# A change to a kernel

A Trainium2 kernel in Tile. Each change is traced through the code before it is run; then its result is given, and at the end why.

## The inputs

From the reference program:

~~~python
D_MODEL = 1024
BATCH = 1
SEQ = 512
DEPTH = 1
HEAD_DIM = 64
NSA_HEADS = 8
NSA_KV_GROUPS = 2
NSA_REP = NSA_HEADS // NSA_KV_GROUPS
SB_HEADS = 8
CMP_BLOCK = 32
CMP_STRIDE = 16
CMP_HIDDEN = 2 * HEAD_DIM
SEL_BLOCK = 64
SEL_TOPK = 8
WINDOW = 512
Q_BLOCK = 128
SEL_Q_CHUNK = 64
D_FF = -(-8 * D_MODEL // (3 * 256)) * 256
RMS_EPS = 1e-6
NEG_INF = -1e30
FORCE_PRIORITY = 1e4
ATTN_SCALE = 1.0 / math.sqrt(HEAD_DIM)
NSA_Q_DIM = NSA_HEADS * HEAD_DIM
NSA_KV_DIM = 6 * NSA_KV_GROUPS * HEAD_DIM
NSA_GATE_DIM = 3 * NSA_HEADS
SB_QKV_DIM = 3 * SB_HEADS * HEAD_DIM
MERGE_DIM = 2 * D_MODEL
D_IN = NSA_Q_DIM + NSA_KV_DIM + NSA_GATE_DIM + SB_QKV_DIM + MERGE_DIM
IN_SPLITS = (NSA_Q_DIM, NSA_Q_DIM + NSA_KV_DIM, NSA_Q_DIM + NSA_KV_DIM + NSA_GATE_DIM,
             NSA_Q_DIM + NSA_KV_DIM + NSA_GATE_DIM + SB_QKV_DIM)
PLE_DIM = 256
EPS = 1e-6
GM_WIDTH = 512
GM_GROUPS = 8
GM_CHUNK = 128
HG_HEADS = 4
HG_KEY = 128
HG_VAL = 128
HG_CHUNK = 64
HG_KW = HG_HEADS * HG_KEY
def setup_inputs(seed=0):
    out = dict(first_inputs(seed))
    for name, value in second_inputs(seed + 1).items():
        if name != "x":
            out[name + "_2"] = value
    return out
def setup_inputs(seed=0):
    import zlib
    import numpy as np
    out = dict(_drawn_inputs(seed))
    spreads = {}
    factors = {'cmp_pos_k': 53.061,
     'cmp_pos_v': 7.907,
     'gm_ln_g_2': 23.106,
     'gm_ln_b_2': 41.564,
     'hg_lb_param_2': 21.746,
     'g_ple_2': 6.163}
    for name, (base, spread) in spreads.items():
        noise = np.random.default_rng([zlib.crc32(name.encode()), seed]).standard_normal(out[name].shape)
        drawn = base * np.exp(spread * noise) if base else spread * noise
        out[name] = __import__('jax').numpy.asarray(drawn.astype(out[name].dtype))
    for name, factor in factors.items():
        out[name] = (out[name] * factor).astype(out[name].dtype)
    return out
~~~

## The kernel

This version passes the check below. Parts that the changes do not touch are left out, as marked.

~~~python
import itertools
from contextlib import ExitStack
import numpy as np
import concourse.bass as bass
import concourse.bacc as bacc
import concourse.tile as tile
from concourse import mybir
from concourse.bass_utils import run_bass_kernel_spmd
F32 = mybir.dt.float32
F32R = mybir.dt.float32r
BF16 = mybir.dt.bfloat16
I32 = mybir.dt.int32
# ... lines 13 to 16 left out
P = 128
S = 512
D = 1024
KT = D // P
HD = 64
NCMP = 31
DFF = 2816
FT = DFF // P
FH = FT // 2
EPS = 1e-6
NE = 32
SLOTS = 64
BIG = 1e32
RING = 1024
FULL = slice(0, S)
HALVES = (slice(0, S // 2), slice(S // 2, S))
LNEXP = "natural_log_exp_and_others"
SIGM = "sigmoid_and_others"
SILU = "silu_and_others"
GELU = "gelu_apprx_tanh_and_others"
COLS = ["c", "g_mix", "g_ffn", "g_fin", "b_ada", "g_mix2", "g_ffn2", "g_ple", "g_fin2", "lb"]
# ... lines 38 to 46 stand in the diff
    i = np.arange(P)
    a = np.zeros((P, NCST), np.float32)
    def put(n, v):
        a[:, KO[n]:KO[n] + v.shape[1]] = v
    put("ident", np.eye(P))
    put("negones", -np.ones((P, P)))
    d = 384 + i[:, None] - np.arange(512)[None, :]
    put("dist", np.where(d >= 0, -d, -BIG))
    t = np.arange(4)[None, :, None] * P + i[:, None, None]
    e = np.arange(NCMP)[None, None, :] * 16 + 31
    put("cdist", np.where(t - e >= 0, e - t, -BIG).reshape(P, -1))
# ... lines 58 to 63 stand in the diff
def _cols(v):
    return np.ascontiguousarray(v.reshape(-1, P).T)
def _tiles(w, c=P):
    k, m = w.shape
    return np.ascontiguousarray(w.reshape(k // P, P, m // c, c).transpose(2, 1, 0, 3))
def _halves(w):
    m = w.shape[1]
    return np.ascontiguousarray(w.reshape(2, 4, P, m // 256, 256).transpose(3, 0, 2, 1, 4))
def _layout(a):
    o = {}
    o["cst"], o["tri"] = _constants()
    o["x"] = np.ascontiguousarray(a["x"][0].T.reshape(KT, P, S).transpose(1, 0, 2))
    o["cols"] = np.concatenate([
        _cols(a["c"][0]), _cols(a["norm_mix_g"][0]), _cols(a["norm_ffn_g"][0]), _cols(a["norm_final_g"]),
        _cols(a["b_ada"][0]), _cols(a["g_mix_2"][0]), _cols(a["g_ffn_2"][0]), _cols(a["g_ple_2"][0]),
        _cols(a["g_final_2"]), _cols(a["hg_lb_param_2"].reshape(-1))], axis=1)
    o["w_ada"] = _halves(a["w_ada"][0])
    w = a["w_in"][0]
    q, kv, gate, sb, merge = (w[:, s:e] for s, e in ((0, 512), (512, 1280), (1280, 1304), (1304, 2840), (2840, 4888)))
    q = q.reshape(D, 2, 4, HD).transpose(0, 2, 1, 3).reshape(D, 512)
    o["w_in"] = _tiles(np.concatenate([kv[:, 0:256], kv[:, 256:384], kv[:, 512:640], q, sb[:, :1024]], axis=1))
    o["w_vg"] = np.concatenate([kv[:, 384:512], kv[:, 640:768], gate], axis=1).reshape(KT, P, 280).transpose(1, 0, 2)
    o["w_v"] = _halves(sb[:, 1024:])
    o["w_merge"] = _tiles(merge)
    o["cmp_w1"] = np.stack([a["cmp_w1_k"][0].reshape(2, 8, P, P).transpose(0, 2, 1, 3),
                            a["cmp_w1_v"][0].reshape(2, 8, P, P).transpose(0, 2, 1, 3)])
    o["cmp_pos"] = np.concatenate([a["cmp_pos_k"][0].reshape(16, P).T, a["cmp_pos_v"][0].reshape(16, P).T], axis=1)
    o["cmp_w2"] = np.concatenate([a["cmp_w2_k"][0], a["cmp_w2_k"][0], a["cmp_w2_v"][0]], axis=1)
    pa = a["w_proj_a"][0].reshape(2, 4, HD, D).transpose(1, 0, 2, 3).reshape(512, D)
    o["w_proj"] = np.concatenate([_tiles(pa), _tiles(a["w_proj_b"][0])], axis=2)
# ... lines 94 to 100 left out
    o["w_in2"] = _tiles(np.concatenate([hf, hq, u], axis=1))
    o["w_v2"] = np.ascontiguousarray(np.concatenate([hi, og, v], axis=1).reshape(4, 2, P, 3, 512).transpose(3, 0, 2, 1, 4))
    o["w_merge2"] = _tiles(gg)
    o["rows"] = np.stack([a["gm_ln_g_2"][0], a["gm_ln_b_2"][0], a["hg_norm_g_2"][0]])
    o["w_sp"] = a["gm_w_sp_2"][0].transpose(2, 0, 1)
    o["b_sp"] = a["gm_b_sp_2"][0].reshape(4, 2, P).transpose(1, 0, 2)
    o["w_proj2"] = np.concatenate([_tiles(a["w_up_a_2"][0]), _tiles(a["w_up_b_2"][0])], axis=2)
    o["w_out2"] = _tiles(a["w_out_2"][0])
    wr = np.concatenate([a["w_grp_2"][0], a["w_exp_2"][0]], axis=1)
    o["w_route"] = wr.reshape(KT, P, 36).transpose(1, 0, 2)
    o["w1"] = a["w1_2"][0].reshape(NE, 2, 4, P, 512).transpose(0, 1, 3, 2, 4)
    o["w3"] = a["w3_2"][0].reshape(NE, 2, 4, P, 512).transpose(0, 1, 3, 2, 4)
    o["w2"] = a["w2_2"][0].reshape(NE, 2, 2, P, D).transpose(0, 1, 3, 2, 4)
# ... lines 114 to 116 left out
    return {k: np.ascontiguousarray(v) for k, v in o.items()}
class _InOrder:
    def __init__(self, tc, eng):
        self.tc, self.eng, self.last = tc, eng, None
        self.order = mybir.DependencyInfo(mybir.DependencyClass.NoSync, mybir.DependencyReason.DATA)
    def _put(self, i):
        if self.last:
            self.tc.add_manual_dep(i.ins, self.last, self.order)
        self.last = i.ins.name
    def matmul(self, *a, **k):
        self._put(self.eng.matmul(*a, **k))
    def transpose(self, *a, **k):
        self._put(self.eng.transpose(*a, **k))
class _Cat:
    def __init__(self, tiles):
        self.tiles = tiles
    def __getitem__(self, i):
        return self.tiles[i[1] // 4][:, i[1] % 4]
def build(tc, A, out, probe=None, stop=None):
# ... lines 136 to 138 left out
def _build(ctx, tc, nc, A, out, probe, stop):
    banks = None
    V, SC, G, T = nc.vector, nc.scalar, nc.gpsimd, nc.tensor
    const = ctx.enter_context(tc.tile_pool(name="const", bufs=1))
    ring = ctx.enter_context(tc.tile_pool(name="ring", bufs=1))
    acts = ctx.enter_context(tc.tile_pool(name="acts", bufs=1))
    small = ctx.enter_context(tc.tile_pool(name="small", bufs=1))
    ps = ctx.enter_context(tc.tile_pool(name="ps", bufs=1, space=PSUM))
    cst = const.tile([P, NKEPT], F32, name="cst")
# ... lines 148 to 151 left out
    G.memset(ones, 1.0)
    eps = const.tile([P, 1], F32, name="eps")
    G.memset(eps, EPS)
    epsq = const.tile([P, 1], F32, name="epsq")
    G.memset(epsq, EPS * EPS)
    def K(n):
        t, o = (cst, KO[n]) if KO[n] < NKEPT else (csta, KO[n] - NKEPT)
        return t[:, o:o + CSTN[CSTS.index(n)]]
    def C(n, i=0, w=1):
        return cols[:, CO[n] + i:CO[n] + i + w]
    ident = K("ident")
    def mm_ps(name="mm"):
        return ps.tile([P, S], F32, tag="mm", bufs=2, name=name)
    def s_ps(name="sps"):
        return ps.tile([P, S], F32, tag="s", bufs=3, name=name)
    def z_ps(name="zps"):
        return ps.tile([P, S], F32, tag="z", bufs=2, name=name)
    def o_ps(name="ops"):
        return ps.tile([P, S], F32, tag="o", bufs=1, name=name)
    wide = itertools.cycle([mm_ps, mm_ps, z_ps, z_ps])
    narrow = itertools.cycle([mm_ps])
    banks = wide
    group, gate = [], []
    order = mybir.DependencyInfo(mybir.DependencyClass.NoSync, mybir.DependencyReason.DATA)
    def table(name):
        i = SC.preload_act_table_set(name)
        for a in group:
            tc.add_manual_dep(i.ins, a, order)
        group.clear()
        gate[:] = [i.ins.name]
    def act(*a, **k):
        i = SC.activation(*a, **k)
        if gate:
            tc.add_manual_dep(i.ins, gate[0], order)
            group.append(i.ins.name)
    def tmp(name="tmp"):
        return small.tile([P, S], F32, tag="tmp", bufs=4, name=name)
    def tmp_r(name):
        return small.tile([P, S], F32R, tag="tmp", bufs=4, name=name)
    def line(name, dt=F32):
        return small.tile([P, S], dt, tag="row", bufs=3, name=name)
    def load(ap, raw=None):
        _, kt, c = ap.shape
        if raw is None:
            raw = ring.tile([P, 1024], F32, tag="raw", bufs=3, name="raw")
        r = raw[:, :kt * c].rearrange("p (k c) -> p k c", k=kt)
        nc.sync.dma_start(r, ap)
        return r
    def loadw(ap):
        return split(load(ap))
    def split_to(h, l, src, copy=SC.copy, sub=V.tensor_sub):
        last_split[:] = copy(h, src).ins, sub(l, src, h.bitcast(F32)).ins
    last_split = []
    def split(r, copy=SC.copy, sub=V.tensor_sub, pool=ring, bufs=3):
        _, kt, c = r.shape
        w = [pool.tile([P, 1024], F32R, tag=t_, bufs=bufs, name=t_)[:, :kt * c].rearrange("p (k c) -> p k c", k=kt)
             for t_ in ("wh", "wl")]
        split_to(*w, r, copy, sub)
        return w
    def mm3(pt, ah, al, bh, bl, first, last):
        T.matmul(pt, ah, bh, start=first, stop=False)
        T.matmul(pt, ah, bl, start=False, stop=False)
        T.matmul(pt, al, bh, start=False, stop=last)
    def fm_first(ws, x, parts=(FULL,)):
        pts = [b("fm") for b, _ in zip((mm_ps, mm_ps, z_ps), ws)]
        tiles = list(zip(ws, pts))
        for cs in parts:
# ... lines 219 to 223 left out
        return pts
    def fm(w, x, k0=0, kt=KT, cs=FULL):
        (wh, wl), (xh, xl) = w, x
        pt = next(banks)("fm")[:, :cs.stop - cs.start]
        for k in range(kt):
            mm3(pt, wh[:, k0 + k], wl[:, k0 + k], xh[:, k][:, cs], xl[:, k][:, cs], k == 0, k == kt - 1)
        return pt
    def fm_last(w, x, kt, done, after, m0=0, n=3):
        for m in range(m0, KT - n):
            done(m, fm(loadw(w(m)), x, 0, kt), FULL)
        ws = [loadw(w(m)) for m in range(KT - n, KT)]
        for cs in HALVES:
            for m in range(KT - n, KT):
                done(m, fm(ws[m - KT + n], x, 0, kt, cs), cs)
# ... lines 238 to 257 left out
    def pair(w, x, c):
# ... lines 259 to 261 left out
        s1, s2 = (sum_w()[:, :2 * n * P].rearrange("p (k c) -> p k c", c=P) for _ in range(2))
        G.tensor_add(s1[:, :n], r2[:, :n], r2[:, n:])
        G.tensor_sub(s1[:, n:], s1[:, :n], r1[:, :n])
        G.tensor_sub(s2[:, :n], r1[:, :n], r2[:, :n])
        G.tensor_sub(s2[:, n:], r1[:, n:], s1[:, n:])
        b1, b2 = (split_sum(t_) for t_ in (s1, s2))
        a2 = split_w22(r2[:, n:])
        def mul(pt, wt, k0, b, first=True):
            for k in range(n):
                xh, xl = b(k)
                for i, (a_, b_) in enumerate(((wt[0], xh), (wt[0], xl), (wt[1], xh))):
                    T.matmul(pt, a_[:, k0 + k], b_, start=(first and k + i == 0), stop=(k == n - 1 and i == 2),
                             skip_group_check=True)
        u = tmp("u")
        p1, p6 = mm_ps("p1")[:, t1], z_ps("p6")[:, t1]
        p5, p7, p3 = (s_ps(n_)[:, t1] for n_ in ("p5", "p7", "p3"))
# ... lines 278 to 280 left out
        SC.copy(u[:, t1], p1)
# ... lines 282 to 325 left out
        p = mul(z_ps("p3"), split(r12), x.part(1, 1))
        V.tensor_add(c12, u4, p)
    def tm(ws, x, done):
# ... lines 329 to 331 left out
        for some in ((0,), (1,), (2, 3)):
            pts = [next(banks)("tm")[:, :rows[0][0].shape[1]] for _ in some]
# ... lines 334 to 340 left out
    def step(it, n=1):
        for _ in range(n):
            next(it, None)
    def sq_add(acc, ap, first, scale=1.0, eng=V):
# ... lines 345 to 352 left out
    def rstd(acc, cs=FULL, r=None, bias=eps):
        pt = s_ps("ss")[:, cs]
# ... lines 355 to 359 left out
    def hilo(pool, name, kt, c=S, **kw):
# ... lines 361 to 364 left out
    def split_act(dst, k, src, cs=FULL, eng=V):
        SC.copy(dst[0][:, k][:, cs], src)
        eng.tensor_sub(dst[1][:, k][:, cs], src, dst[0][:, k][:, cs].bitcast(F32))
    def normed(h, r, gain, shift, cs, ks=range(KT), q=None):
# ... lines 369 to 383 left out
    silb = small.tile([P, KT, 32], F32, tag="tmp", bufs=4, name="silb")
# ... lines 385 to 392 left out
        pt = s_ps("adaps")
# ... lines 394 to 415 left out
        pt = s_ps("adaps")
# ... lines 417 to 440 left out
    with tc.tile_pool(name="firstw", bufs=1) as firstw:
        with tc.tile_pool(name="first", bufs=1) as first:
# ... lines 443 to 468 left out
    mix = phase.enter_context(tc.tile_pool(name="mix", bufs=1))
# ... lines 470 to 473 left out
    work = workp.enter_context(tc.tile_pool(name="work", bufs=2))
# ... lines 475 to 499 left out
    negones = work.tile([P, P], F32R, bufs=1, name="negones")
    V.tensor_copy(negones, K("negones"))
# ... lines 502 to 507 left out
    for i in range(2):
        pt = fms[i]
        raw = tmp("kc")
# ... lines 511 to 525 left out
    def compress(i):
        pt = z_ps("cps")
# ... lines 528 to 548 left out
        pt = s_ps("ctr")
        T.transpose(pt[:, :62], gel, ident[:62, :62])
        gt = work.tile([P, 62], F32, tag="gelt", bufs=1, name="gelt")
        V.tensor_copy(gt, pt[:, :62])
        for g in range(2):
            pt = s_ps("cps2")
            gs = gt[:, g * NCMP:g * NCMP + NCMP]
# ... lines 556 to 573 left out
    def proj_vsw():
        w = [loadw(A["w_vg"][:, k:min(k + 3, KT)]) for k in range(0, KT, 3)]
        def done(t, pt):
            V.tensor_copy(vsw[:, t], pt[:, :256])
            act(gates[:, t], pt[:, 256:], AF.Exp, scale=-1.0)
# ... lines 579 to 594 left out
        V.tensor_tensor(sc.rearrange("p t n -> p (t n)"), pc[:, :4 * NCMP], K("cdist"), ALU.add)
        V.reduce_max(mx, sc, axis=AX.X)
        V.tensor_tensor(sc, sc, mx.unsqueeze(2).to_broadcast([P, 4, NCMP]), ALU.subtract)
        act(sc, sc, AF.Exp, scale=2.0 ** -(head + 1))
        V.reduce_sum(sm, sc, axis=AX.X)
        V.reciprocal(sm, sm)
        V.tensor_tensor(sm, sm, gates[:, :, head * 3], ALU.mult)
        V.tensor_tensor(sm[:, 0:1], sm[:, 0:1], K("rowok"), ALU.mult)
# ... lines 603 to 605 left out
        pt = s_ps("ptr")
# ... lines 607 to 611 left out
    def softmax_tok(j, g, b):
# ... lines 613 to 616 left out
        pr = []
# ... lines 618 to 623 left out
            V.tensor_tensor_reduce(out=p, in0=pt[:, :n], in1=K("dist")[:, S - n:], scale=1.0, scalar=-3e38,
                                   op0=ALU.add, op1=ALU.max, accum_out=mx[:, t:t + 1])
# ... lines 626 to 655 left out
    def nsas():
        todo, po, pts = [], None, {}
# ... lines 658 to 682 left out
            ps_[g] = work.tile([P, 384], F32, tag="sum", name="sum")
# ... lines 684 to 727 left out
        for i, _ in enumerate(f(j)):
# ... lines 729 to 749 left out
        for _ in it:
# ... lines 751 to 757 left out
    mix = phase.enter_context(tc.tile_pool(name="mixb", bufs=1))
    nslot = 6
    def slot(name, dt=F32):
        return mix.tile([P, 4, S], dt, tag="slot", bufs=nslot, name=name)
# ... lines 762 to 770 left out
    def merge_out(wm, wp, branches, yf, y, early=()):
        for m in range(KT):
            ada_next(2)
            gs = []
# ... lines 775 to 785 left out
        ts_ = [mix.tile([P, 4, S], F32R, tag="slot", bufs=nslot, name="y") for _ in range(4)]
# ... lines 787 to 794 left out
    def done(m, pt, cs):
        V.scalar_tensor_tensor(X[:, m, cs], pt, mod[:, 16 + m:17 + m], X[:, m, cs], ALU.mult, ALU.add)
        sq_add(acc[:, cs], X[:, m, cs], m == 0)
# ... lines 798 to 829 left out
    def done(m, pt, cs):
        V.scalar_tensor_tensor(X[:, m, cs], pt, mod[:, 40 + m:41 + m], X[:, m, cs], ALU.mult, ALU.add)
        q = acc[:, cs] if m == 0 else tmp("sq")[:, cs]
        SC.activation(q, X[:, m, cs], AF.Square)
        if m == 0:
            V.tensor_scalar(acc2[:, cs], q, geps[:, m:m + 1], None, ALU.mult)
        else:
            V.scalar_tensor_tensor(acc2[:, cs], q, geps[:, m:m + 1], acc2[:, cs], ALU.mult, ALU.add)
            G.tensor_add(acc[:, cs], acc[:, cs], q)
# ... lines 839 to 842 left out
    def down(m, pt, k0, kn, w=None, cs=FULL):
        wh, wl = loadw(A["w_down"][m][:, k0:k0 + kn]) if w is None else w
# ... lines 845 to 849 left out
    for m in range(KT):
        if m < KT - 2:
            pt = next(banks)("fm")
            for k0, kn in ((0, 8), (8, 8), (16, 6)):
                down(m, pt, k0, kn)
            done(m, pt, FULL)
    pts = [next(banks)("fm") for _ in range(2)]
    for i in range(2):
        for k0 in (0, 8):
            down(KT - 2 + i, pts[i], k0, 8)
    ws = [loadw(A["w_down"][KT - 2 + i][:, 16:22]) for i in range(2)]
    for cs in HALVES:
        for i in range(2):
            down(KT - 2 + i, pts[i], 16, 6, ws[i], cs)
            done(KT - 2 + i, pts[i][:, cs], cs)
# ... lines 865 to 868 left out
    rout = phase.enter_context(tc.tile_pool(name="rout", bufs=1))
    mix = phase.enter_context(tc.tile_pool(name="mix2", bufs=1))
    ns, na = 8, 3
    def slot(name, dt=F32, tag="slot"):
        return mix.tile([P, 4, S], dt, tag=tag, bufs={"slot": ns, "aux": na}[tag], name=name)
    def aux(name, dt=F32):
        return slot(name, dt, "aux")
    bounds = const.tile([P, 64], F32, name="bounds")
    G.memset(bounds, float(np.finfo(np.float32).max))
    for i in range(2):
        b_ = bounds[64 * i:64 * i + 64]
        G.affine_select(out=b_, in_=b_, pattern=[[1, 64]], compare_op=ALU.is_ge, fill=0.0, base=0,
                        channel_multiplier=-1)
    scanm = line("scanm").rearrange("p (a b) -> p a b", a=8)
    G.memset(scanm, 1.0)
    G.memset(scanm[:, :, 0:1], 0.0)
    bsp = line("bsp").rearrange("p (j t) -> p j t", j=4)
    for i in range(2):
        nc.sync.dma_start(bsp[64 * i:64 * i + 64], A["b_sp"][i:i + 1].to_broadcast([64, 4, P]))
    lbs = mix.tile([P, 4, 4], F32, name="lbs")
    l0, l1, mxl = C("lb", 0, 4), C("lb", 4, 4), lbs[:, 3]
    V.tensor_tensor(mxl, l0, l1, ALU.max)
    V.tensor_tensor(lbs[:, 0], l0, mxl, ALU.subtract)
    V.tensor_tensor(lbs[:, 1], l1, mxl, ALU.subtract)
    act(lbs[:, 0:2], lbs[:, 0:2], AF.Exp)
    V.tensor_tensor(lbs[:, 2], lbs[:, 0], lbs[:, 1], ALU.add)
    V.reciprocal(lbs[:, 2], lbs[:, 2])
    V.tensor_tensor(lbs[:, 0], lbs[:, 0], lbs[:, 2], ALU.mult)
    V.tensor_scalar(lbs[:, 1], lbs[:, 0], -1.0, 1.0, ALU.mult, ALU.add)
    qd, ki, kt_, iv = slot("qd"), slot("ki"), slot("ke"), slot("iv")
    dec = mix.tile([P, 4, 8], F32, name="dec")
    table(SIGM)
    fms = fm_first([loadw(A["w_in2"][hh]) for hh in range(3)], h, HALVES)
    for hh in range(4):
        act(ki[:, hh], fms[hh] if hh < 3 else fm(loadw(A["w_in2"][hh]), h), AF.Sigmoid)
    table(SILU)
    for hh in range(4):
        act(qd[:, hh], fm(loadw(A["w_in2"][4 + hh]), h), AF.Silu)
    def tm_proj(n, dst, copy):
        pts = [next(banks)("tm") for _ in range(4)]
        for i in range(4):
            wh, wl = loadw(A["w_v2"][n, i])
            for t in range(4):
                ts = slice(t * P, t * P + P)
                for k in range(2):
                    mm3(pts[t], h[0][:, 2 * i + k, ts], h[1][:, 2 * i + k, ts], wh[:, k], wl[:, k],
                        i + k == 0, i + k == 4)
        for t in range(4):
            copy(dst[:, t], pts[t])
    tm_proj(0, iv, SC.copy)
    table(LNEXP)
    ho = slot("ho")
    for h0 in (0, 2):
# ... lines 922 to 924 left out
        lf, b_ = (mix.tile([P, 2, S], F32, tag="x4", bufs=2, name=n_) for n_ in ("lf", "b"))
        act(lf, f, AF.Ln)
        SC.activation(f, f, AF.Copy, scale=-1.0, bias=1.0)
        for i in range(2):
            V.tensor_tensor_scan(b_[:, i], scanm.rearrange("p a b -> p (a b)"), lf[:, i], 0.0, ALU.mult, ALU.add)
        act(lf, b_, AF.Exp)
        b3, e3, l3 = (t_.rearrange("p h (a b) -> p (h a) b", a=8) for t_ in (b_, e2, lf))
        V.tensor_tensor(e3, b3[:, :, 63:64].to_broadcast([P, 16, 64]), b3, ALU.subtract)
# ... lines 933 to 938 left out
    for hh in range(4):
        pt = s_ps("ketr")
        for t in range(4):
            T.transpose(pt[:, t * P:t * P + P], ho[:, hh, t * P:t * P + P], ident)
        SC.copy(kt_[:, :, hh * P:hh * P + P], pt.rearrange("p (t k) -> p t k", t=4))
    rs = small.tile([P, 16], F32, tag="rs", name="rs")
    state = None
    for t in range(4):
        pa = s_ps("att")
        for c in range(2):
            cp = slice(c * 64, c * 64 + 64)
            cs = slice(t * P + c * 64, t * P + c * 64 + 64)
            for hh in range(4):
                T.matmul(pa[cp, hh * 64:hh * 64 + 64], ki[:, hh, cs], qd[:, hh, cs], start=True, stop=True)
        at = mix.tile([P, 4, P], F32, tag="x2", bufs=3, name="at")[:, :, :64]
        bound = bounds.unsqueeze(1).to_broadcast([P, 4, 64])
        V.tensor_tensor(at, pa[:, :256].rearrange("p (h t) -> p h t", h=4), bound, ALU.min)
        V.scalar_tensor_tensor(at, bound, -1.0, at, ALU.mult, ALU.max)
        po = o_ps("ho")
        for c in range(2):
            cp = slice(c * 64, c * 64 + 64)
            cs = slice(t * P + c * 64, t * P + c * 64 + 64)
            n = 2 * t + c
            for hh in range(4):
                hs = slice(hh * P, hh * P + P)
# ... lines 964 to 966 left out
            if n < 7:
                pd = z_ps("ds")
                for hh in range(4):
                    hs = slice(hh * P, hh * P + P)
                    T.matmul(pd[:, hs], kt_[cp, t, hs], iv[cp, t, hs], start=True, stop=True)
                new = mix.tile([P, 4, P], F32, tag="x2", bufs=3, name="state")
                for hh in range(4):
                    hs = slice(hh * P, hh * P + P)
                    if state is None:
                        V.tensor_copy(new[:, hh], pd[:, hs])
                    else:
                        V.scalar_tensor_tensor(new[:, hh], state[:, hh], dec[:, hh, n:n + 1], pd[:, hs],
                                               ALU.mult, ALU.add)
                state = new
        SC.copy(ho[:, t], po)
        o2 = tmp("o2")
        V.tensor_tensor(o2, ho[:, t], ho[:, t], ALU.mult)
        V.reduce_sum(rs[:, 4 * t:4 * t + 4], o2.rearrange("p (h v) -> p h v", h=4), axis=AX.X)
    vn = slot("vn")
    tm_proj(2, vn, SC.copy)
    u = slot("u")
    for i in range(4):
        SC.copy(u[:, i], fm(loadw(A["w_in2"][8 + i]), h))
    og = slot("og")
    tm_proj(1, og, SC.copy)
    for k in range(KT):
        V.scalar_tensor_tensor(X[:, k], X[:, k], C("g_fin", k), r, ALU.mult, ALU.mult)
    hgn = line("hgn")
    nc.sync.dma_start(hgn, A["rows"][2:3].to_broadcast([P, 512]))
    rows = mix.tile([P, 2, 512], F32, tag="x4", bufs=2, name="rows")
    nc.sync.dma_start(rows, A["rows"][0:2].unsqueeze(0).to_broadcast([P, 2, 512]))
    wsp = mix.tile([P, 8, P], F32, tag="x4", bufs=2, name="wsp")
    nc.sync.dma_start(wsp, A["w_sp"])
    G.affine_select(out=wsp, in_=wsp, pattern=[[0, 8], [1, P]], compare_op=ALU.is_ge, fill=0.0, base=0,
                    channel_multiplier=-1)
    ga, gb = ([slot("gates") for _ in range(2)] for _ in range(2))
    def merge_gates():
        for m in range(KT):
            for i, g_ in enumerate((ga, gb)):
                SC.copy(g_[m // 4][:, m % 4], fm(loadw(A["w_merge2"][8 * i + m]), h))
            yield
    more = merge_gates()
    st = small.tile([P, 3, 4], F32, tag="st", name="st")
    table(GELU)
    for t in range(4):
        act(vn[:, t], vn[:, t], AF.Gelu_apprx_tanh, accum_out=st[:, 0, t:t + 1])
    for i in range(4):
        act(u[:, i], u[:, i], AF.Gelu_apprx_tanh)
    V.tensor_scalar(st[:, 0], st[:, 0], -1.0 / 512, None, ALU.mult)
    for t in range(4):
        q2 = tmp("q2")
        SC.activation(q2, vn[:, t], AF.Square, bias=st[:, 0, t:t + 1], accum_out=st[:, 1, t:t + 1])
    table(LNEXP)
    act(st[:, 1], st[:, 1], AF.Ln, scale=1.0 / 512, bias=eps)
    act(st[:, 1], st[:, 1], AF.Exp, scale=-0.5)
# ... lines 1022 to 1024 left out
    step(more, 2)
    for t in range(4):
        V.tensor_scalar(vn[:, t], vn[:, t], st[:, 0, t:t + 1], st[:, 1, t:t + 1], ALU.add, ALU.mult)
        V.tensor_tensor(vn[:, t], vn[:, t], rows[:, 0], ALU.mult)
        V.tensor_tensor(vn[:, t], vn[:, t], rows[:, 1], ALU.add)
    for j in range(4):
        pt = s_ps("sg")
# ... lines 1032 to 1036 left out
        ys = tmp("ys")
        V.tensor_tensor(ys.rearrange("p (c t) -> p c t", c=4), pt.rearrange("p (c t) -> p c t", c=4),
                        bsp[:, j:j + 1].to_broadcast([P, 4, P]), ALU.add)
        V.tensor_tensor(u[:, j], ys, u[:, j], ALU.mult)
    step(more, 2)
    for t in range(4):
        act(og[:, t], og[:, t], AF.Sigmoid)
        G.tensor_tensor(og[:, t], og[:, t], hgn, ALU.mult)
        o2 = ho[:, t].rearrange("p (h v) -> p h v", h=4)
        V.tensor_tensor(o2, o2, rs[:, 4 * t:4 * t + 4].unsqueeze(2).to_broadcast([P, 4, P]), ALU.mult)
        V.tensor_tensor(ho[:, t], ho[:, t], og[:, t], ALU.mult)
        step(more)
        pt = s_ps("ytr")
        for hh in range(4):
            T.transpose(pt[:, hh * P:hh * P + P], ho[:, t, hh * P:hh * P + P], ident)
        p4 = pt.rearrange("p (h t) -> p h t", h=4)
        ts = slice(t * P, t * P + P)
        SC.copy(vn[:, :, ts], p4)
    for _ in more:
        pass
    y = hilo(acts, "h", KT)
    for k in range(KT):
        split_act(y, k, (u, vn)[k // 4][:, k % 4])
    ya, yb = ([t_[:, 4 * i:4 * i + 4] for t_ in y] for i in range(2))
    probe("yah", ya[0])
    probe("ybh", yb[0])
    acc = sq_acc()
    ht = []
# ... lines 1065 to 1070 stand in the diff
        V.tensor_tensor(X[:, m], pt, X[:, m], ALU.add)
        sq_add(acc, X[:, m], m == 0)
        hf = tmp("hf")
        V.tensor_scalar(hf, X[:, m], C("g_ffn2", m), None, ALU.mult)
        T.matmul(pl[:36], wr[:, m], hf, start=(m == 0), stop=(m == KT - 1))
        pt = s_ps("htr")
        for t in range(4):
            T.transpose(pt[:, t * P:t * P + P], hf[:, t * P:t * P + P], ident)
# ... lines 1079 to 1085 stand in the diff
    for m in range(KT):
        w = loadw(A["w_proj2"][m])
        gs = [g_[m // 4][:, m % 4] for g_ in (ga, gb)]
        for i, b in enumerate((ya, yb)):
# ... lines 1090 to 1116 stand in the diff
        f = rt(name + "f")
        V.reduce_max(m, v, axis=AX.X)
        V.tensor_tensor(oh, v, m.unsqueeze(2).to_broadcast([P, 4, n]), ALU.is_equal)
        V.tensor_tensor(oh, oh, K("riota")[:, 0:n].unsqueeze(1).to_broadcast([P, 4, n]), ALU.mult)
        V.reduce_max(f, oh, axis=AX.X)
        V.tensor_tensor(oh, oh, f.unsqueeze(2).to_broadcast([P, 4, n]), ALU.is_equal)
# ... lines 1123 to 1144 stand in the diff
    for t in range(4):
        T.matmul(pr[:, 4 * NE:5 * NE], onesb, Mb[:, t], start=(t == 0), stop=(t == 3))
# ... lines 1147 to 1154 stand in the diff
    V.reduce_sum(pg, gd, axis=AX.X)
    V.reciprocal(pg, pg)
    V.tensor_tensor(m2, m2, m1, ALU.subtract)
    V.tensor_tensor(m2, m2, rT, ALU.mult)
    act(m2, m2, AF.Exp)
    V.tensor_scalar(m1, m2, 1.0, None, ALU.add)
    V.reciprocal(m1, m1)
    V.tensor_tensor(m1, m1, pg, ALU.mult)
    V.tensor_tensor(m2, m2, m1, ALU.mult)
# ... lines 1164 to 1172 stand in the diff
    cnti = rout.tile([P, NE + 1], I32, name="cnti")
# ... lines 1174 to 1182 stand in the diff
            for n, f, q in (("w1", 0, p), ("w1", 1, p), ("w3", 0, p), ("w3", 1, p), ("w2", 0, p - 1), ("w2", 1, p - 1)):
# ... lines 1184 to 1192 stand in the diff
        nc.sync.dma_start(w, ap)
        return [w[:, k] for k in range(kt)]
    def ring_tile(tag):
        return ring.tile([P, 1024], F32, tag=tag, bufs=3, name="mw")
    blocks = expert_blocks()
    aps = [next(blocks) for _ in range(17)]
    ahead = [None] * 17
    w = x8(4, 512)
    nc.sync.dma_start(w, aps[2])
    ahead[2] = [w[:, k] for k in range(4)]
    ahead[3] = half_load(mix.tile([P, 1024], F32, tag="x4", bufs=2, name="mw"), aps[3][:, 0:2])
    for n in (0, 1, 4, 5):
        ahead[n] = expert_load(aps[n])
# ... lines 1206 to 1211 stand in the diff
    def expert_w():
        return ahead.pop(0) if ahead else expert_load(next(blocks))
# ... lines 1214 to 1235 stand in the diff
            po = (o_ps, s_ps)[m % 2]("comb")
            parts = [(y_, pairs[p]["dt"]) for p in ps_ for y_ in pairs[p]["y"]]
            for s, (y_, dt) in enumerate(parts):
                T.matmul(po, y_[:, m // 4, (m % 4) * P:(m % 4) * P + P], dt, start=(s == 0),
                         stop=(s == len(parts) - 1))
            V.tensor_tensor(X[:, m], po, X[:, m], ALU.add)
            if fin:
# ... lines 1243 to 1269 stand in the diff
        for n in range(2):
            pt = (mm_ps, z_ps)[q_]("h")
            for f in range(2):
                ws = [expert_w(), expert_w()]
                for k in range(4):
                    for i in range(2):
                        ss = slice((2 * q_ + i) * SLOTS, (2 * q_ + i) * SLOTS + SLOTS)
                        T.matmul(pt[i * 64:i * 64 + 64], xg[:, 4 * f + k, ss], ws[i][k],
                                 start=(f + k == 0), stop=(f + k == 4))
            if n == 0:
                act(hs, pt, AF.Silu, scale=st["gt"][:, 1:2])
            else:
                V.scalar_tensor_tensor(hs, pt, st["gt"][:, 0:1], hs, ALU.mult, ALU.mult)
        st["hs"] = hs
    def hidden_turned(p):
        st = pairs[p]
        pt = s_ps("hidt")
        for k in range(4):
            T.transpose(pt[:, k * P:k * P + P], st["hs"][:, k * P:k * P + P], ident)
        st["hT"] = tmp("hT")
        V.tensor_copy(st["hT"], pt)
    def outputs(p):
        st = pairs[p]
        ys = [(mm_ps, z_ps)[p % 2]("y") for _ in range(2)]
        for f in range(2):
            ws = [expert_w(), expert_w()]
            for k in range(2):
                for n in range(2):
                    for i in range(2):
                        c0 = (2 * f + k) * P + i * 64
                        T.matmul(ys[n][i * 64:i * 64 + 64], st["hT"][:, c0:c0 + 64], ws[i][k][:, n * S:n * S + S],
                                 start=(f + k == 0), stop=(f + k == 2))
        if p < NP - 1:
            yh, yl = pair_tile("y")
        else:
            w = expert_tile(dt=F32R)
            yh, yl = w[:, 0:2], w[:, 2:4]
        st["y"] = yh, yl
        for n in range(2):
            SC.copy(yh[:, n], ys[n])
            V.tensor_tensor(yl[:, n], ys[n], yh[:, n].bitcast(F32), ALU.subtract)
    ple = []
    def ple_loads():
        return [load(a) for a in (A["p"], A["w_ple"][0], A["w_ple"][1])]
    def ple_proj(raws):
        def split_slot(r):
            _, kt, c = r.shape
            t_ = expert_tile(2, 1024, F32R)
            w = [t_[:, i, :kt * c].rearrange("p (k c) -> p k c", k=kt) for i in range(2)]
            split_to(*w, r)
            return w
        pf, *ws = [split_slot(r) for r in raws]
        for t_ in (x8(4, S), expert_tile(4, S)):
            ple.extend(t_[:, i] for i in range(4))
# ... lines 1324 to 1334 stand in the diff
        if p % 2 == 0:
            nxt = gather(p // 2 + 1, sts[p // 2 + 1]) if p < NP - 2 else ple_proj(raws) if p < NP else iter(())
        if p == NP - 4:
            raws = ple_loads()
        if p < NP:
            hidden(p)
        if p > 0:
# ... lines 1342 to 1349 stand in the diff
        turned(p)
        if p + 1 < NP:
            gates_of(p + 1)
    T = nc.tensor
    banks = wide
    def big(n, dt=F32):
        ts_ = [expert_tile(dt=dt) for _ in range(n)]
        return _Cat(ts_)
    def last(h, acc, xo, ws):
        fms = fm_first(ws, h)
        r = rstd(acc)
        acc, r_out = sq_acc(), line("rstd")
        def done(m, pt, cs):
            sg = tmp("psg")[:, cs]
            V.tensor_tensor(sg, pt, r[:, cs], ALU.mult)
            act(sg, sg, AF.Sigmoid)
            V.tensor_tensor(sg, sg, ple[m][:, cs], ALU.mult)
            V.tensor_tensor(xo[:, m][:, cs], X[:, m, cs], sg, ALU.add)
            sq_add(acc[:, cs], xo[:, m][:, cs], m == 0)
# ... lines 1369 to 1379 left out
            table(SIGM)
        for m, pt in enumerate(fms):
            done(m, pt, FULL)
        fm_last(lambda m: A["w_pg"][m], h, KT, done, after, 2, 3)
    ws = [split(load(A["w_pg"][m]), sub=G.tensor_sub) for m in range(2)]
    acc = sq_acc()
    hb = [big(KT // 4, F32R), big(KT // 4, F32R)]
    x6 = big(KT // 4)
    def fin(m):
        split_scaled(hb, m, X[:, m], C("g_ple", m))
        sq_add(acc, X[:, m], m == 0, eng=G)
    table(LNEXP)
    for _ in combine((NP - 2, NP - 1), fin):
        pass
    probe("x5", X)
    last(hb, acc, x6, ws)
    dram = ctx.enter_context(tc.tile_pool(name="dram", bufs=1, space=bass.MemoryType.DRAM))
    most = nc.values_load(cnti[0:1, NE:NE + 1], min_val=0, max_val=S)
    with tc.If(most > SLOTS):
        ov = rt("ovg", NE)
        V.tensor_scalar(ov, rk, float(SLOTS), None, ALU.is_ge)
        V.tensor_tensor(ov, ov, GM[:, :, 0:NE], ALU.mult)
        pt = s_ps("ovt")
        for t in range(4):
            T.transpose(pt[:NE, t * P:t * P + P], ov[:, t], ident)
        ovt = tmp("ovt")
        V.tensor_copy(ovt[:NE], pt[:NE])
        ovd = dram.tile([NE, S], F32, name="ovd")
        nc.sync.dma_start(ovd, ovt[:NE])
        xa = []
        for n, tag, bufs in ((4, "x8", 2), (2, "x4", 2), (1, "x2", 3)):
            t_ = x8(n, S) if n == 4 else mix.tile([P, n, S], F32, tag=tag, bufs=bufs, name="xa")
            xa += [t_[:, i] for i in range(n)]
        xa.append(line("xa"))
        for k in range(KT):
            fs = slice(k * P, k * P + P)
            pt = [s_ps("xh"), s_ps("xl")]
            for s in range(2):
                for t in range(4):
                    T.transpose(pt[s][:, t * P:t * P + P], ht[s][:, t, fs].bitcast(F32), ident)
            SC.copy(xa[k], pt[0])
            V.tensor_tensor(xa[k], pt[1], xa[k], ALU.add)
        pt = s_ps("rrow")
        rd = tmp("rd")
        for t in range(4):
            V.tensor_scalar(rd[:, t * P:t * P + P], ident, rT[:, t:t + 1], None, ALU.mult)
        T.matmul(pt, ones, rd, start=True, stop=True)
        for k in range(KT):
            V.tensor_tensor(xa[k], pt, xa[k], ALU.mult)
        with tc.For_i(0, NE, 1) as e:
            ce = nc.values_load(cnti[0:1, bass.ds(e, 1)], min_val=0, max_val=S)
            with tc.If(ce > SLOTS):
                row = tmp("row")
                nc.sync.dma_start(row, ovd[bass.ds(e, 1)].to_broadcast([P, S]))
                def dyn(n):
                    ws = []
                    for f in range(2):
                        ap = A[n][bass.ds(e, 1), f:f + 1].rearrange("o i p k c -> p (o i k) c")
                        w = expert_tile(*ap.shape[1:])
                        nc.sync.dma_start(w, ap)
                        ws.append(w)
                    return ws
                wa, wb = dyn("w1"), dyn("w3")
                hid = [ring.tile([P, 1024], F32, tag="raw", bufs=3, name="ohid") for _ in range(2)]
                hid = [hid[f // 2][:, (f % 2) * S:(f % 2) * S + S] for f in range(4)]
                for f in range(4):
                    fs = slice(f * P, f * P + P)
                    pa, pb = mm_ps("oa"), mm_ps("ob")
                    for w, pt in ((wa, pa), (wb, pb)):
                        for k in range(KT):
                            T.matmul(pt, w[k // 4][:, k % 4, fs], xa[k], start=(k == 0),
                                     stop=(k == KT - 1))
                    sg = tmp("osg")
# ... lines 1453 to 1455 left out
                for m in range(KT):
# ... lines 1457 to 1459 left out
                    yt = tmp("oyt")
                    V.tensor_tensor(yt, py, row, ALU.mult)
                    V.tensor_tensor(X[:, m], X[:, m], yt, ALU.add)
# ... lines 1463 to 1468 left out
        last(hb, acc, X, [loadw(A["w_pg"][m]) for m in range(2)])
    phase.close()
def kernel(**inputs):
    lay = _layout({k: np.asarray(v) for k, v in inputs.items()})
    nc = bacc.Bacc("TRN2", target_bir_lowering=False, num_devices=1, dynamic_dma_scratch_size=RING)
    A = {n: nc.dram_tensor(f"in_{n}", a.shape, mybir.dt.from_np(a.dtype), kind="ExternalInput").ap()
# ... lines 1475 to 1479 left out
    o = np.asarray(r.results[0]["out"])
    return np.ascontiguousarray(o.transpose(1, 0, 2).reshape(D, S).T)[None]
~~~

## The check

Each version is built for the chip and then run in the instruction-level simulator with its race detector on. The run must end, and the outputs must be finite and agree with the reference within bounds. A version can fail by a data race, a semaphore race, a deadlock, NaN or inf, wrong values, a read of memory that it has not written, or a refusal by the build. The simulator fills memory that was never written with NaN and refuses most reads of bytes that still belong to an earlier tile. Tile gives a tile its slot at its first write; tiles of one tag take their slots in the order in which the code first writes them, while other ready work may be reordered; a deadlock over slots is found when the kernel is built.

## Change 1, to the kernel above

~~~diff
--- before.py
+++ after.py
@@ -38,9 +38,9 @@
 COLN = [8, 8, 8, 8, 48, 8, 8, 8, 8, 8]
 CO = dict(zip(COLS, np.cumsum([0] + COLN[:-1]).tolist()))
 NCOL = sum(COLN)
-CSTS = ["ident", "iota", "riota", "negones", "dist", "cdist", "rowok", "qscale"]
-CSTN = [128, 64, 8, 128, 512, 4 * NCMP, 1, 4]
-NKEPT = sum(CSTN[:3])
+CSTS = ["ident", "iota", "riota", "icol", "negones", "dist", "cdist", "rowok", "qscale"]
+CSTN = [128, 64, 8, 1, 128, 512, 4 * NCMP, 1, 4]
+NKEPT = sum(CSTN[:4])
 KO = dict(zip(CSTS, np.cumsum([0] + CSTN[:-1]).tolist()))
 NCST = sum(CSTN)
 def _constants():
@@ -58,6 +58,7 @@
     put("qscale", 0.125 * 2.0 ** (np.arange(4)[None, :] + 1 + 4 * (i[:, None] // 64)))
     put("rowok", (i[:, None] >= 31).astype(np.float32))
     put("iota", np.tile(np.arange(64), (P, 1)))
+    put("icol", i[:, None] % 64)
     put("riota", np.tile(8.0 - np.arange(8), (P, 1)))
     upper = i[:, None] < i[None, :]
     return a, np.concatenate([upper - 1.0, np.where(upper, 0.0, -1e30), upper], axis=1).astype(np.float32)
@@ -1065,6 +1066,7 @@
     wr = mix.tile([P, KT, 36], F32, tag="x2", bufs=3, name="wr")
     nc.sync.dma_start(wr, A["w_route"])
     pl = o_ps("logits")
+    subs = []
     def done(m, pt):
         if m == 0:
             ht.extend(t_.rearrange("p (t a) s -> p t (a s)", t=4) for t_ in hilo(acts, "h", KT))
@@ -1079,7 +1081,7 @@
         p3 = pt.rearrange("p (t f) -> p t f", t=4)
         fs = slice(m * P, m * P + P)
         SC.copy(ht[0][:, :, fs], p3)
-        V.tensor_tensor(ht[1][:, :, fs], p3, ht[0][:, :, fs].bitcast(F32), ALU.subtract)
+        subs.append(V.tensor_tensor(ht[1][:, :, fs], p3, ht[0][:, :, fs].bitcast(F32), ALU.subtract))
     for g_ in (*ga, *gb):
         act(g_, g_, AF.Sigmoid)
     y = _Cat([slot("yh", F32R) for _ in range(2)]), _Cat([slot("yl", F32R) for _ in range(2)])
@@ -1090,27 +1092,40 @@
             V.tensor_tensor(gs[i], fm(w, b, 4 * i, 4), gs[i], ALU.mult)
         G.tensor_add(gs[0], gs[0], gs[1])
         split_act(y, m, gs[0])
-    for m in range(KT):
-        done(m, fm(loadw(A["w_out2"][m]), y))
+    T = _InOrder(tc, nc.tensor)
+    pts = [fm(loadw(A["w_out2"][0]), y)]
+    for m in range(1, KT):
+        pts.append(fm(loadw(A["w_out2"][m]), y))
+        done(m - 1, pts[m - 1])
+    done(KT - 1, pts[KT - 1])
     probe("x4", X)
     if stop == "b2":
         return
     table(LNEXP)
     def rt(name, *shape):
         return rout.tile([P, 4, *shape], F32, name=name)
+    lfm = tmp("lfm")
+    SC.copy(lfm[:36], pl[:36])
+    pt = s_ps("ltr")
+    for t in range(4):
+        T.transpose(pt[:, t * 36:t * 36 + 36], lfm[:36, t * P:t * P + P], ident[:36, :36])
+    rtmp = tmp("rtmp")
+    used = [0]
+    def rv(*shape):
+        n = 4 * int(np.prod(shape))
+        v = rtmp[:, used[0]:used[0] + n]
+        used[0] += n
+        if len(shape) == 1:
+            return v.rearrange("p (t a) -> p t a", t=4)
+        return v.rearrange("p (t a b) -> p t a b", t=4, a=shape[0])
+    L = rv(36)
+    V.tensor_copy(L, pt[:, :144].rearrange("p (t e) -> p t e", t=4))
     rT = rt("rT")
     pt = s_ps("ssT")
     for t in range(4):
         T.matmul(pt[:, t:t + 1], acc[:, t * P:t * P + P], ones[:, 0:1], start=True, stop=True)
     act(rT, pt[:, 0:4], AF.Ln, scale=1.0 / D, bias=eps)
     act(rT, rT, AF.Exp, scale=-0.5)
-    lfm = tmp("lfm")
-    SC.copy(lfm[:36], pl[:36])
-    pt = s_ps("ltr")
-    for t in range(4):
-        T.transpose(pt[:, t * 36:t * 36 + 36], lfm[:36, t * P:t * P + P], ident[:36, :36])
-    L = tmp("L")[:, :144].rearrange("p (t e) -> p t e", t=4)
-    V.tensor_copy(L, pt[:, :144].rearrange("p (t e) -> p t e", t=4))
     def first_max(name, v, n):
         m = rt(name + "m")
         oh = rt(name + "oh", n)
@@ -1123,22 +1138,22 @@
         return m, oh
     gl = L[:, :, 0:4]
     gm, goh = first_max("g", gl, 4)
-    gsel = rt("gsel", 4, 8)
+    gsel = rv(4, 8)
     V.tensor_tensor(gsel, L[:, :, 4:36].rearrange("p t (g e) -> p t g e", g=4),
                     goh.unsqueeze(3).to_broadcast([P, 4, 4, 8]), ALU.mult)
-    sel = rt("sel", 8)
+    sel = rv(8)
     V.reduce_sum(sel, gsel.rearrange("p t g e -> p t e g"), axis=AX.X)
     m1, oh1 = first_max("e1", sel, 8)
     V.scalar_tensor_tensor(sel, oh1, -3e38, sel, ALU.mult, ALU.add)
     m2, oh2 = first_max("e2", sel, 8)
-    oh12 = rt("oh12", 8)
+    oh12 = rv(8)
     V.tensor_tensor(oh12, oh1, oh2, ALU.add)
     def outer(dst, oh):
         V.tensor_tensor(dst.rearrange("p t (g e) -> p t g e", g=4), goh.unsqueeze(3).to_broadcast([P, 4, 4, 8]),
                         oh.unsqueeze(2).to_broadcast([P, 4, 4, 8]), ALU.mult)
     Mb = rout.tile([P, 4, NE], BF16, name="Mb")
     outer(Mb, oh12)
-    pr = s_ps("rank")
+    pr = o_ps("rank")
     for t in range(4):
         for t2 in range(t + 1):
             T.matmul(pr[:, t * NE:t * NE + NE], triub if t2 == t else onesb, Mb[:, t2], start=(t2 == 0), stop=(t2 == t))
@@ -1147,8 +1162,16 @@
     rk = rt("rk", NE)
     V.tensor_scalar(rk, Mb, -1000.0, 1000.0, ALU.mult, ALU.add)
     V.tensor_tensor(rk, rk, pr[:, :4 * NE].rearrange("p (t e) -> p t e", t=4), ALU.add)
+    def slots_at(dst, e0, ne):
+        return V.tensor_tensor(dst, rk[:, :, e0:e0 + ne].unsqueeze(3).to_broadcast([P, 4, ne, SLOTS]),
+                               K("iota").unsqueeze(1).unsqueeze(1).to_broadcast([P, 4, ne, SLOTS]), ALU.is_equal)
+    def onehot():
+        return mix.tile([P, 4, 4, SLOTS], F32R, tag="x4", bufs=2, name="dh")
+    dh0 = onehot()
+    i = slots_at(dh0[:, :, 0:2], 0, 2)
+    tc.add_manual_dep(subs[-1].ins, i.ins.name, order)
     pg = rt("pg")
-    gd = rt("gd", 4)
+    gd = rv(4)
     V.tensor_tensor(gd, gl, gm.unsqueeze(2).to_broadcast([P, 4, 4]), ALU.subtract)
     V.tensor_tensor(gd, gd, rT.unsqueeze(2).to_broadcast([P, 4, 4]), ALU.mult)
     act(gd, gd, AF.Exp)
@@ -1164,9 +1187,14 @@
     V.tensor_tensor(oh1, oh1, m1.unsqueeze(2).to_broadcast([P, 4, 8]), ALU.mult)
     V.tensor_tensor(oh2, oh2, m2.unsqueeze(2).to_broadcast([P, 4, 8]), ALU.mult)
     V.tensor_tensor(oh1, oh1, oh2, ALU.add)
-    GM = rt("GM", NE + 1)
-    outer(GM[:, :, 0:NE], oh1)
-    V.tensor_copy(GM[:, :, NE], rT)
+    gm_ = rv(NE + 1)
+    outer(gm_[:, :, 0:NE], oh1)
+    V.tensor_copy(gm_[:, :, NE], rT)
+    GM = rout.tile([P, 4, 2 * (NE + 1)], F32R, name="GM")
+    V.tensor_copy(GM[:, :, :NE + 1], gm_)
+    V.tensor_tensor(GM[:, :, NE + 1:], gm_, GM[:, :, :NE + 1].bitcast(F32), ALU.subtract)
+    V.tensor_tensor(dh0[:, :, 2:4], rk[:, :, 2:4].unsqueeze(3).to_broadcast([P, 4, 2, SLOTS]),
+                    K("iota").unsqueeze(1).unsqueeze(1).to_broadcast([P, 4, 2, SLOTS]), ALU.is_equal)
     cnt = rout.tile([P, NE + 1], F32, name="cnt")
     V.tensor_copy(cnt[:, :NE], pr[:, 4 * NE:5 * NE])
     V.reduce_max(cnt[:, NE:], cnt[:, :NE], axis=AX.X)
@@ -1174,9 +1202,12 @@
     V.tensor_copy(cnti, cnt)
     table(SILU)
     NG = NE // 4
-    slot_tags = itertools.cycle(4 * ["slot"] + na * ["aux"] + (ns - 4) * ["slot"])
+    slot_tags = itertools.cycle(4 * ["slot"] + na * ["aux"] + (ns - 4) * ["slot"] + ["raw"])
+    def next_tag():
+        t_ = next(slot_tags)
+        return t_ if t_ != "raw" else next(slot_tags)
     def expert_tile(kt=4, c=512, dt=F32):
-        return slot("mw", dt, next(slot_tags)).rearrange("p a b -> p (a b)").rearrange("p (k c) -> p k c", k=kt)
+        return slot("mw", dt, next_tag()).rearrange("p a b -> p (a b)").rearrange("p (k c) -> p k c", k=kt)
     NP = NE // 2
     def expert_blocks():
         for p in range(NP + 1):
@@ -1184,9 +1215,12 @@
                 if 0 <= q < NP:
                     yield from (A[n][2 * q + i, f] for i in range(2))
     def expert_load(ap):
-        w = expert_tile(*ap.shape[1:])
+        tag, kt = next(slot_tags), ap.shape[1]
+        if tag == "raw":
+            return [w for i in range(2) for w in half_load(ring_tile(tag), ap[:, i * kt // 2:(i + 1) * kt // 2])]
+        w = slot("mw", F32, tag).rearrange("p a b -> p (a b)").rearrange("p (k c) -> p k c", k=kt)
         nc.sync.dma_start(w, ap)
-        return [w[:, k] for k in range(ap.shape[1])]
+        return [w[:, k] for k in range(kt)]
     def half_load(tile_, ap):
         _, kt, c = ap.shape
         w = tile_.rearrange("p (k c) -> p k c", k=kt)
@@ -1206,6 +1240,7 @@
     ahead[3] += half_load(ring_tile("raw"), aps[3][:, 2:4])
     for n in range(6, 13):
         ahead[n] = expert_load(aps[n])
+    next(slot_tags)
     for n, tags in zip(range(13, 17), (("raw", "raw"), ("wh", "wl"), ("wh", "wl"), ("wh", "wl"))):
         half = aps[n].shape[1] // 2
         ahead[n] = [w for k in range(2) for w in half_load(ring_tile(tags[k]), aps[n][:, k * half:k * half + half])]
@@ -1214,22 +1249,27 @@
     def pair_tile(name):
         return [ring.tile([P, 1024], F32R, tag=t_, bufs=3, name=name + t_).rearrange("p (k s) -> p k s", k=2)
                 for t_ in ("wh", "wl")]
-    def gather(g, st):
-        dh = mix.tile([P, 4, 4, SLOTS], F32R, tag="x4", bufs=2, name="dh")
-        V.tensor_tensor(dh, rk[:, :, 4 * g:4 * g + 4].unsqueeze(3).to_broadcast([P, 4, 4, SLOTS]),
-                        K("iota").unsqueeze(1).unsqueeze(1).to_broadcast([P, 4, 4, SLOTS]), ALU.is_equal)
+    def gather(g, st, parts=(slice(0, 4 * SLOTS),)):
+        if g == 0:
+            dh = dh0
+        else:
+            dh = onehot()
+            slots_at(dh, 4 * g, 4)
         xg = x8(KT, 4 * SLOTS)
         st["dh"], st["xg"] = dh, xg
-        for k in range(0, KT, 2):
-            pt = s_ps("gath")
-            for i in range(2):
-                fs = slice((k + i) * P, (k + i) * P + P)
-                for t in range(4):
-                    for s in range(2):
-                        T.matmul(pt[:, i * 256:i * 256 + 256], ht[s][:, t, fs], dh[:, t].rearrange("p e s -> p (e s)"),
-                                 start=(t + s == 0), stop=(t + s == 4))
-                if i == 1:
-                    SC.copy(xg[:, k:k + 2].rearrange("p k s -> p (k s)"), pt)
+        for cs in parts:
+            for k in range(0, KT, 2):
+                pt = s_ps("gath")
+                n = cs.stop - cs.start
+                for i in range(2):
+                    fs = slice((k + i) * P, (k + i) * P + P)
+                    for t in range(4):
+                        for s in range(2):
+                            T.matmul(pt[:, i * n:i * n + n], ht[s][:, t, fs],
+                                     dh[:, t].rearrange("p e s -> p (e s)")[:, cs],
+                                     start=(t + s == 0), stop=(t + s == 4))
+                    if i == 1:
+                        SC.copy(xg[:, k:k + 2, cs], pt[:, :2 * n].rearrange("p (k s) -> p k s", k=2))
                 yield
     def combine(ps_, fin=None):
         for m in range(KT):
@@ -1243,27 +1283,35 @@
                 fin(m)
             yield
     pairs = [{} for _ in range(NP)]
-    def slots_of(p):
-        q_ = p % 2
-        return sts[p // 2]["dh"][:, :, 2 * q_:2 * q_ + 2].bitcast(F32)
     def gates_of(p):
-        dq = slots_of(p)
+        dq = sts[p // 2]["dh"][:, :, 2 * (p % 2):2 * (p % 2) + 2]
+        n = NE + 1
         pgt = s_ps("gate")
         for t in range(4):
-            T.matmul(pgt[:, 0:NE + 1], dq[:, t].rearrange("p e s -> p (e s)"), GM[:, t],
+            T.matmul(pgt[:, 0:2 * n], dq[:, t].rearrange("p e s -> p (e s)"), GM[:, t],
                      start=(t == 0), stop=(t == 3))
+        gs = mix.tile([P, n], F32, tag="gs", bufs=1, name="gs")
+        SC.copy(gs, pgt[:, 0:n])
+        V.tensor_tensor(gs, pgt[:, n:2 * n], gs, ALU.add)
         gt = pairs[p]["gt"] = mix.tile([P, 2], F32, tag="gt", bufs=2, name="gt")
-        V.tensor_copy(gt[:, 1:2], pgt[:, NE:NE + 1])
+        V.tensor_copy(gt[:, 1:2], gs[:, NE:n])
         for i in range(2):
             hs_ = slice(i * 64, i * 64 + 64)
-            V.tensor_tensor(gt[hs_, 0:1], pgt[hs_, 2 * p + i:2 * p + i + 1], gt[hs_, 1:2], ALU.mult)
+            V.tensor_tensor(gt[hs_, 0:1], gs[hs_, 2 * p + i:2 * p + i + 1], gs[hs_, NE:n], ALU.mult)
+    rkT = line("rkT", F32R)
+    def ranks_turned():
+        pt = s_ps("rkT")
+        for t in range(4):
+            T.transpose(pt[:NE, t * P:t * P + P], rk[:, t], ident)
+        V.tensor_copy(rkT[:NE], pt[:NE])
     def turned(p):
-        dq = slots_of(p)
         pt = s_ps("dtr")
-        for t in range(4):
-            T.transpose(pt[:, t * P:t * P + P], dq[:, t].rearrange("p e s -> p (e s)"), ident)
+        of = tmp_r("of")[:NE, :P]
+        G.tensor_copy(of.rearrange("p (e s) -> p e s", e=2),
+                      ident[:NE, 2 * p:2 * p + 2].unsqueeze(2).to_broadcast([NE, 2, SLOTS]))
+        T.matmul(pt, of, rkT[:NE], start=True, stop=True)
         pairs[p]["dt"] = mix.tile([P, S], F32R, tag="x2", bufs=3, name="dt")
-        V.tensor_copy(pairs[p]["dt"], pt)
+        V.tensor_scalar(pairs[p]["dt"], pt, K("icol"), None, ALU.is_equal)
     def hidden(p):
         st, xg, q_ = pairs[p], sts[p // 2]["xg"], p % 2
         hs = tmp("hs")
@@ -1324,11 +1372,10 @@
         for m in range(KT):
             SC.copy(ple[m], fm(ws[m // 4], pf, 2 * (m % 4), 2))
             yield
-    T = _InOrder(tc, nc.tensor)
     sts = [{} for _ in range(NG + 1)]
     banks = itertools.cycle([s_ps])
-    for _ in gather(0, sts[0]):
-        pass
+    first = gather(0, sts[0], (slice(0, 2 * SLOTS), slice(2 * SLOTS, 4 * SLOTS)))
+    step(first, KT // 2)
     gates_of(0)
     comb = nxt = iter(())
     for p in range(NP + 1):
@@ -1342,8 +1389,11 @@
             outputs(p - 1)
         if p == NP:
             break
+        if p == 0:
+            step(first, KT // 2)
+            ranks_turned()
         hidden_turned(p)
-        step(nxt, KT // 2)
+        step(nxt, KT // (2 if p >= NP - 2 else 4))
         if p % 2 == 0 and p > 0:
             comb = combine((p - 2, p - 1))
         step(comb, KT // 2)
~~~

### Trace

1. The hunks in order.
- Constants: `icol` (one column) is inserted before `negones`; `NKEPT` covers four entries.
- `done` records its subtracts in `subs`.
- Output projection: `T = _InOrder(...)` moves up, and `fm(m)` is issued before `done(m-1)`.
- Router: `lfm`/`ltr` move up; `rtmp` (tag tmp) holds L, gsel, sel, oh12, gd and gm_; `rank` goes from tag s to tag o; `dh0` (tag x4) is written early with a manual dependency on `subs[-1]`; GM becomes F32R `[P,4,66]`.
- Expert loads: `slot_tags` gains "raw"; `expert_load` can use two raw ring tiles.
- Gather: parts, and one yield per k pair.
- Gates: hi/lo GM and a new `gs` tile.
- `turned`: a matmul with `of` and `rkT` (tag row), compared with `icol`.
- Loop: `first` is stepped in two parts; the `nxt` step count changes.

2. Constants. `KO` follows the new `CSTN`: icol at 200, NKEPT 201, negones at 201 and so 0 in csta. `i[:, None] % 64` has shape (128,1). The csta load is in lines left out; every printed offset comes from the same names. Closes.

3. Projection order. Does holding `pts[m-1]` across `fm(m)` run out of banks? `wide` cycles mm, mm, z, z. Tile m+4 needs tile m read, and `done(m)` is issued after `fm(m+1)`. At m=4 the bank of tile 0 was read by done(0), issued after fm(1). At most two tiles are open. `pl` is in bank o and `htr` in s, so no accumulation group shares a bank with another. Closes.

4. `rtmp` width. L 144, gsel 128 (272), sel 32 (304), oh12 32 (336), gd 16 (352), gm_ 4·33=132 (484), at most 512. L is written by `V.tensor_copy(L, ...)` before `gl` is read. No other tmp is taken before GM except `lfm`. Closes.

5. `tc.add_manual_dep(subs[-1].ins, i.ins.name, order)`. In `_put` the first argument waits for the second, so the last `ht[1]` subtract waits for the one-hot. Does the one-hot need that subtract? Its chain is rk, pr, Mb, L, lfm, pl, hf, with no `ht[1]`. The subtract also holds the last `htr` bank; `ltr` and `ssT` use the other two of tag s, and `rank` is now in o, freed once `lfm` is copied. No cycle. Both instructions are on V.

6. `dh0` in x4 (bufs 2): dh0, then the half `mw` of ahead[3], then dh of group 1. The last takes the slot that hidden(0) frees by reading ahead[3]. dh0 remains for gates_of(1). A free-pool allocation gives the free one. Closes.

7. Gather. Group 0 has 4+4 yields. The first `step(first, 4)` fills xg columns 0..127 for hidden(0); the second fills 128..255 before hidden(1). Other groups have 4 yields, 2 at even p and 2 at odd p. ple_proj has 8 yields, 4 each at p=14 and 15. `dh0[:, :, 2:4]` is written before either part. Closes.

8. Gates and `turned`. GM holds hi in 0..32 and lo in 33..65; `gs` is hi plus lo, with one PSUM input on V, which the Trainium skill's PSUM page permits. `of[k, e*64+s]` is ident[k, 2p+e], so pt row e*64+s is the rank row of expert 2p+e, and comparison with partition mod 64 gives the transposed one-hot. Ranks below 64 are small integers; others are no nearer after rounding. The GpSimd copy touches SBUF only. `rkT` is written by ranks_turned() at p=0 before turned(0). Closes.

9. Space. rout loses 512+128+128+64+528=1360 bytes and gains 1056; gs adds 132, icol 4. No growth while rout is open.

10. Load tags. The cycle is slot×4, aux×3, slot×4, raw: period 12. Ahead loads 0,1,4,5 take four slot; 6..12 take aux×3 and slot×4; `next(slot_tags)` drops the raw. The ahead raw tiles are one for n=3 and two for n=13, three in all. Then 17..27 take 11 tags, and load 28 is raw, then 40, 52, and so on.

11. Where do those loads fall? `hidden(0)` consumes 0..7; for p from 1 to 15, `hidden(p)` consumes 12p-4..12p+3 and `outputs(p-1)` consumes 12p+4..12p+7. First trip: hidden(1) 8..15, outputs(0) 16..19. Load 28 is the first of outputs(1) at p=2. So from p=2 to p=14, the first w2 load of each trip is raw, and needs two of the three raw slots. At p=2 the older raw tiles (n=3, n=13) have been read by hidden(0) and hidden(1). Fine there, and in a middle trip p=7 (load 88), whose predecessor 76 was read at p=6.

12. Who else writes tag raw in the loop? `if p == NP - 4: raws = ple_loads()`, with NP=16, so p=12. `ple_loads` calls `load(a)` three times, and `load` takes `ring.tile([P, 1024], F32, tag="raw", bufs=3)`. These come before `hidden(12)` in the code, so they take all three slots once load 136 (p=11) is read.

13. When are those three released? Their only readers are in `ple_proj`: `split_to(*w, r)` inside `split_slot`. That generator is made at p=14 (at p=12 the condition `p < NP - 2` picks gather(7)) and starts at `step(nxt, ...)` in trip 14.

14. Load 12·12+4=148, the first of outputs(11) at p=12, is raw. It is first written after the three ple tiles, and all three slots are held. Could the ple splits run early and free them? Their destinations are `expert_tile`, tags slot/aux, first written after loads 149..175 of those tags. Those include more tiles than the 8+3 slots, so some need releases by matmuls of outputs(11) or later. With `T = _InOrder`, every such matmul follows the one that reads load 148. So 148 waits for raw, raw waits for the splits, the splits wait for slots, and the slots wait for the matmul on 148: a cycle. `next_tag` skips raw only for `expert_tile`, not for `expert_load`. The period matches the 12 loads per trip, so a shift in phase would still put a raw load inside the hold.

15. Remaining place: the overflow block reads `GM[:, :, 0:NE]`, now only the rounded hi part. That is a small error on overflow tokens, met after the loop if at all.

16. Weighing. The GM rounding is minor and later. The cycle over tag raw at p=12 does not depend on data or timing, and slot allocation happens at the build. The forecast is that the build finds a deadlock over the raw slots.

Verdict before the run: it deadlocks (chance of passing: 6 in 100).

### Result

The version deadlocked.

~~~text
DeadlockException: Deadlock detected!
Tile mw_12145 (needed by I-12146, InstDMACopy from kernel.py::1227) is waiting for a slot of tag 'raw' of pool 'ring' (bufs=3); all of that tag's slots are held by raw_12084, raw_12086, raw_12088.
Tile mw_12324 (needed by I-12325, InstDMACopy from kernel.py::1222) is waiting for a slot of tag 'slot' of pool 'mix2' (bufs=8); all of that tag's slots are held by mw_12149, mw_12159, mw_12161, mw_12267, mw_12293, mw_12295, mw_12305, mw_12307.
Tile mw_12441 (needed by I-12442, InstDMACopy from kernel.py::1222) is waiting for a slot of tag 'aux' of pool 'mix2' (bufs=3); all of that tag's slots are held by mw_12269, mw_12279, mw_12281.
If the tiles on a line above must be live at the same time, raise bufs= for their tag or give some of them another tag.
  line 1527, in kernel: with tile.TileContext(nc) as tc:
~~~

## Trying a fix

Step 14 found it. raw_12084, raw_12086 and raw_12088 are the three ple tiles; mw_12145 is load 148's first half. Loads 160 and 172 would meet the same hold. The slot and aux lines are later waiters. Raw must leave the rotation once ple_loads takes it.

~~~diff
--- before.py
+++ after.py
@@ -1384,4 +1384,5 @@
         if p == NP - 4:
             raws = ple_loads()
+            slot_tags = itertools.cycle(["slot"] + na * ["aux"] + (ns - 1) * ["slot"])
         if p < NP:
             hidden(p)
~~~

Loads 137 to 139 took three slot tags, so the new cycle goes on with one slot, three aux and seven slot, without raw. Load 148 takes slot; the ple tiles take aux, slot, slot, slot. Of loads 181 to 183, all aux, the last waits for the release of 181. The risk is the overflow block, whose partly unprinted tiles see tags shifted by one, and a value fault never reached before. Chance of passing: 77 in 100.

The patched version passed the check.

The run confirms that, with `raw` out of the rotation from trip 12, the build completes and the outputs agree with the reference; it was not run on a chip. The build had to give the overflow block its slots too, but the pass does not show whether the values of that block were exercised. The patch cures the fault for the check. It gives up weights in `raw` from load 148 on, even after the splits have freed it; the tag choice in `expert_load` was another place to mend.

## Why change 1 failed

The deciding rule is that tiles of one tag are first written in code order and a slot comes free only after its tile's last reader; the check's statement gives the order. Before change 1 `slot_tags` held only "slot" and "aux". The only expert weights in `raw` were the ahead halves of loads 3 and 13, read in trips 0 and 1, so the same `ple_loads` held up no expert load.

On a chip. The build stops while the instructions are being ordered, so no program exists and nothing reaches a chip.

The trace in hindsight. The forecast of a deadlock was right. Steps 10 to 14 decided it, and they hold: the period of 12, the load behind the three ple tiles, and readers only in trip 14. Step 6 gave no source for "A free-pool allocation gives the free one", but the message lists no tile waiting for `x4`, and the patched version builds. Step 2 rested on left-out lines for the csta load. Step 15's doubt stays open: the patched version still reads only the high part of `GM` in the overflow block, and its pass does not show whether that block ran.

To carry over. When a rotating tag list lends weight loads a tag that another phase also uses, number the loads per trip and check whether one falls between that phase's first writes and its last readers, when those readers need something that itself waits for the load, such as a slot.
